# A change to a kernel

A Trainium2 kernel in raw Bass. Each change is traced through the code before it is run; then its result is given, and at the end why.

## The inputs

From the reference program:

~~~python
D_MODEL = 1024
BATCH = 1
SEQ = 256
DEPTH = 2
HEAD_DIM = 64
MIX_WIDTH = D_MODEL
DIFF_WIDTH = MIX_WIDTH // 2
MOBA_WIDTH = MIX_WIDTH - DIFF_WIDTH
DIFF_HEADS = DIFF_WIDTH // (2 * HEAD_DIM)
DIFF_V_DIM = 2 * HEAD_DIM
MOBA_HEADS = MOBA_WIDTH // HEAD_DIM
PROJ_WIDTH = 3 * DIFF_WIDTH + 3 * MOBA_WIDTH
N_BIAS_HEADS = DIFF_HEADS + MOBA_HEADS
D_FF = ((8 * D_MODEL // 3 + 127) // 128) * 128
CONV_WIDTH = 3
DIFF_Q_BLOCK = 128
MOBA_BLOCK = 256
MOBA_TOPK = 3
MOBA_Q_CHUNK = 64
REL_BUCKETS = 32
REL_MAX_EXACT = REL_BUCKETS // 2
REL_MAX_DISTANCE = 1024
NORM_EPS = 1e-6
GRID_W = 64
CTX_LEN = 256
CONV_W = 1024
CONV_K = 3
N_HEADS = 8
N_KV_HEADS = 2
HEAD_DIM_2 = 128
GROUP = N_HEADS // N_KV_HEADS
Q_BLOCK = 128
ROPE_THETA = 10000.0
ROPE_AXIS_DIM = HEAD_DIM_2 // 2
ROPE_PAIRS = ROPE_AXIS_DIM // 2
ATTN_SCALE = HEAD_DIM_2 ** -0.5
GLA_HEADS = 4
GLA_DK = D_MODEL // 2
GLA_DV = D_MODEL
GLA_DKH = GLA_DK // GLA_HEADS
GLA_DVH = GLA_DV // GLA_HEADS
GLA_RANK = 16
def setup_inputs(seed=0):
    out = dict(first_inputs(seed))
    for name, value in second_inputs(seed + 1).items():
        if name != "x":
            out[name + "_2"] = value
    return out
def setup_inputs(seed=0):
    import zlib
    import numpy as np
    out = dict(_drawn_inputs(seed))
    spreads = {}
    factors = {'qk_norm_g': 3.873,
     'diff_subln_g': 4.694,
     'ln_ffn_g': 3.244,
     'conv_b': 3.219,
     'g_post_2': 16.659,
     'q_norm_g_2': 33.803,
     'k_norm_g_2': 30.843,
     'b_decay_fwd_2': 21.482,
     'b_decay_bwd_2': 8.0,
     'gla_norm_g_2': 32.101,
     'b_gate_2': 8.0}
    for name, (base, spread) in spreads.items():
        noise = np.random.default_rng([zlib.crc32(name.encode()), seed]).standard_normal(out[name].shape)
        drawn = base * np.exp(spread * noise) if base else spread * noise
        out[name] = __import__('jax').numpy.asarray(drawn.astype(out[name].dtype))
    for name, factor in factors.items():
        out[name] = (out[name] * factor).astype(out[name].dtype)
    return out
~~~

## The kernel

This version passes the check below. Parts that the changes do not touch are left out, as marked.

~~~python
import concourse.bass as bass
from concourse import mybir
import math
from itertools import chain
import numpy as np
F32 = mybir.dt.float32
F32R = mybir.dt.float32r
U8 = mybir.dt.uint8
I32 = mybir.dt.int32
ALU = mybir.AluOpType
ACT = mybir.ActivationFunctionType
AX = mybir.AxisListType
ADD, SUB, MUL, MAX, MIN = ALU.add, ALU.subtract, ALU.mult, ALU.max, ALU.min
# ... lines 14 to 56 left out
        self.eng, self.met, self.last = eng, {}, None
        self.counts = isinstance(eng, Counter)
    def tick(self, signal, *names):
        signal.n += signal.step
        for name in names:
            signal.at[name] = signal.n
        self.last = (signal, signal.n)
        return signal.sem, signal.step
    def free(self, bank, name):
        self.last = (bank, bank.at[name])
        return bank.sem, 1
    def wait_ge(self, signal, name):
        value = name if isinstance(name, int) else signal.at.get(name, 1) if self.counts else signal.at[name]
        if self.met.get(id(signal), 0) < value:
            self.met[id(signal)] = value
            self.eng.wait_ge(signal.sem, value)
# ... lines 73 to 105 left out
class Schedule:
    def __init__(self, order):
        self.order, self.used, self.steps, self.use = order, [], [], {}
        self.free, self.let_at, self.uses = [True] * 8, [0] * 8, [[] for _ in range(8)]
        self.loads = self.splits = self.nsplit = self.gets = 0
# ... lines 111 to 115 left out
    def add(self, *step):
        self.steps.append(step)
    def take(self, ring, name):
        b = min((b for b in ring if self.free[b]), key=lambda b: self.let_at[b])
        self.free[b] = False
        self.use[name] = (b, len(self.uses[b]) + 1, self.uses[b][-1] if self.uses[b] else None)
        self.uses[b].append(name)
        return name
    def give(self, name):
        b = self.use[name][0]
        assert self.uses[b][-1] == name
        self.free[b] = True
        self.let_at[b] = max(self.let_at) + 1
# ... lines 129 to 140 left out
    def split_upto(self, n, later=False):
        while self.order is not None and self.splits <= n and self.splits < len(self.order):
            u = self.splits
            self.load_upto(u + NR - 1)
            if u not in self.loaded:
                break
            if self.order[u][3] == "split":
                q = self.nsplit % NS
                if q in self.held:
                    break
                self.held.add(q)
                eng = "pool" if self.split_on[self.nsplit % len(self.split_on)] else "dve"
                self.nsplit += 1
                self.ready[u] = (q, eng)
                self.slot_before[u] = self.slots[q]
                self.slots[q] = u
                self.off_raw.add(u)
                self.add("split", u)
                self.pending.append(u)
            self.splits += 1
        if not later:
            self.lows()
    def get_w(self, name, idx, cols=1024, kind="split"):
        self.used.append((name, idx, cols, kind))
        u = self.gets
        self.gets += 1
        if self.order is not None:
            assert self.order[u] == (name, idx, cols, kind)
            self.lows()
            self.split_upto(min(u + NS + 1, self.limit), self.later)
# ... lines 171 to 180 left out
    def group_n(self, key, name, g, tiles, ring, src, by_tile=False, ahead=PF, cut=False, made=()):
        for t in tiles:
            self.take(ring, key + (t,))
        if by_tile:
            us = [self.get_w(name, g * 4 + u) for u in range(4)]
            for t in tiles:
                at = 0
                if cut and t == tiles[-1]:
                    at = 2
                    self.add("gn_tile", key, t, us[:at], src, True, 0)
# ... lines 191 to 193 left out
                self.add("gn_tile", key, t, us[at:], src, t == tiles[-1], at)
                if t == tiles[-1]:
                    for u in us[at:]:
                        self.put_w(u)
                    if ahead:
                        self.split_upto(self.gets - 1 + ahead)
                yield t
            return
        for i in range(4):
            u = self.next_made(made) if made else self.get_w(name, g * 4 + i)
            self.add("gn", key, i, u, tiles, src)
            self.put_w(u)
            yield
    def norm(self, tag, ring, side=(), ahead=0):
        side = iter(side)
        self.add("stats", tag)
# ... lines 210 to 214 left out
    def norm_late(self, tag, ring, side=(), ahead=0):
# ... lines 216 to 220 left out
        self.add("stats", tag)
        drain(side)
    def norm_between(self, tag, ada_ring, units):
        self.limit = self.gets + len(units) - 1
# ... lines 225 to 229 left out
        self.load_upto(self.gets + NR - 1)
# ... lines 231 to 234 left out
        self.split_upto(self.gets)
        self.add("stats", tag)
        return made
    def norm_filled(self, tag, ada_ring, units):
        self.limit = self.gets + len(units) - 1
        made = [self.get_w(*unit) for unit in units]
        self.add("stats", tag)
# ... lines 242 to 244 left out
        for n, _ in enumerate(self.fill(1)):
            if n == 4:
                self.load_upto(self.gets + NR - 1)
# ... lines 248 to 252 left out
        self.split_upto(self.gets)
        return made
    def next_made(self, made):
        self.split_upto(self.gets + NS)
        return made.pop(0)
    def products(self, tag, ring, first=None):
# ... lines 259 to 307 left out
    def qkv(self, l, made=()):
        pend = None
        for sec in range(6):
            for i, _ in enumerate(self.group_n(("qkv", l, sec), f"w_in{l}", sec, (0, 1), LO4, (f"a{l}",),
# ... lines 312 to 317 left out
                if (i, sec) == (2, 2):
                    self.limit = 1 << 30
                    self.split_upto(self.gets + NS)
# ... lines 321 to 330 left out
                if i == 0 and sec == 5:
                    self.limit = self.splits
                    self.split_upto(self.limit)
                if i == 0 and pend in (1, 3):
                    self.qk_scale(l, pend)
                if i == 1 and sec == 5:
# ... lines 337 to 339 left out
                    self.split_upto(self.gets + NS)
# ... lines 341 to 353 left out
            if ends is not None:
                self.add("y_sq", l, ends[2])
            if u in us:
                n = self.take((4, 5), ("sc", l, u))
                self.add("scores", l, u)
                self.give(n)
            if u - 1 in us:
                self.add("probs", l, u - 1)
            if ends is not None:
                self.add("y", l, ends[2])
                self.give(ends)
                ends = None
            if u - LT in turned:
                n = self.take((4, 5), ("tr", l, u - LT))
                self.add("turn", l, u - LT)
                self.give(n)
            if u - LV in turned:
                v = u - LV
                i, per = (v % 8 // 2 % 2, 2) if v < 8 else (v % 4, 4)
                n = ("pv", l, v // 4)
                if i == 0:
                    self.take((6, 7), n)
                self.add("values", l, v)
                if i == per - 1:
                    ends = n
                    if u == us[-1] + LV:
                        self.add("y_sq", l, n[2])
                        self.add("y", l, n[2])
                        self.give(n)
            yield
    def y_turn(self, l, k2):
        n = self.take((4, 5), ("yT", l, k2))
        self.add("y_turn", l, k2)
        self.give(n)
    def begin(self):
        ring = (2, 3, 4, 5, 6)
        self.load_upto(0)
        self.add("start2")
        turned = self.products("a0", ring, self.take(ring, ("prod", "a0", 0)))
        self.add("warm_one", ("prod", "a0", 0), 5)
        for unit in range(2):
            next(turned)
            next(turned)
            self.limit = unit
# ... lines 398 to 404 stand in the diff
    def begun(self, turned):
        self.limit = 2
        self.split_upto(2)
        drain(turned)
        yield
        self.limit = 3
        self.split_upto(3)
        self.add("bias")
        self.add("bias_rows")
        self.give(("bias",))
        self.add("bias_back")
        yield
        self.limit = 1 << 30
        self.add("stats", "a0")
        yield
        yield
    def block1(self, l):
        if l:
            made = self.norm_between("a1", (3,), [("w_in1", i) for i in range(2)])
        else:
            made, turned = (), self.begin()
        if l:
            self.add("mark", f"qkv{l}")
        rows, heads = self.qkv(l, made), self.attn1(l, range(16))
        for n, _ in enumerate(rows):
            if n < 4 and l == 0:
                next(turned)
            if n == 4:
                if l == 0:
                    self.add("cs")
                self.add("lam", l)
            if n == FIRST - 1:
                self.later = True
                if l == 0:
                    self.add("picks")
                self.add("mark", f"attn{l}")
            if n in BESIDE:
                next(heads)
            if n == EARLY_Y:
                self.y_turn(l, 0)
        out = [self.group_n(("wo", l, g), f"w_out{l}", g, (0, 1), LO4, ("Y", l)) for g in range(2)]
        for unit in range(4):
            if unit == 2:
                self.later = False
                self.lows()
            for g in range(2):
                next(out[g])
                if unit == 3:
                    for t in range(2):
                        self.add("res1", l, g, t)
                        self.give(("wo", l, g, t))
                for step in BEHIND[2 * unit + g]:
                    if step:
                        self.y_turn(l, step)
                    else:
                        next(heads)
        drain(heads)
        made = self.norm_filled(f"f{l}", (7,), [(f"w_up{l}", i) for i in (0, FF_TILES, 1)])
        self.ada_ring = (3,)
        for t in range(2):
            for g in range(2):
                self.take((4 + 2 * t + g,), ("dn", l, t, g))
        self.add("mark", f"ffn{l}")
        for j in range(FF_TILES + 2):
            if l == 0 and 2 <= j < 20:
                next(self.ada)
            if l == 1 and 6 <= j < 22:
                if j % 2 == 0:
                    turned = self.take(LO4, ("prod", "c0", (j - 6) // 2))
                self.add("prod_half", "c0", (j - 6) // 2, j % 2)
            if j < FF_TILES:
                n = self.take(LO4 if l else (0, 1, 2), ("up", l, j))
                for side in range(2):
# ... lines 478 to 483 stand in the diff
                self.add("ctx_in")
# ... lines 485 to 496 stand in the diff
            if j == 3 and l == 1:
                self.add("rope", 0)
            if j >= 2:
                u = self.get_w(f"w_down{l}", j - 2)
                self.add("down", l, j - 2, u)
                self.put_w(u)
        for t in range(2):
            for g in range(2):
                self.add("res2", l, t, g)
                self.give(("dn", l, t, g))
    def gla_queries(self, l, src, first=0):
        for ft in range(first, 4):
            u = self.get_w(f"wgq{l}", ft)
            n = self.take(LOW6 if l else ALL8, ("gq", l, ft))
            self.add("gq", l, ft, u, src)
            self.put_w(u)
            self.give(n)
            yield
    def decays(self, l, s, ring):
        self.add("mark", f"gla{l}{s}")
        for i in range(4):
            self.take(ring, ("gd", l, s, i))
            self.add("gdec", l, s, i)
        yield
        self.add("gdec2", l, s)
        yield GAPS[l][0]
        self.add("gln", l, s)
        for i in range(4):
            self.give(("gd", l, s, i))
        yield GAPS[l][1]
        self.add("gexp", l, s)
        yield
    def doubling(self, l, s, ring):
        full = gla_full(s, l)
        if full:
            self.take(ring, ("gp", l, s, -1, 0))
            self.add("gprod", l, s, -1)
            yield LEAD[l][s]
        for j in range(SPANS + full):
            if full and j < SPANS:
                for hp in level_parts(j):
                    self.take(ring, ("gp", l, s, j, hp))
            if full:
# ... lines 540 to 613 left out
            yield
    def heads(self, l, which, tl):
        for t in tl:
            self.add("head_sum", l, which, t)
            yield
        self.add("head_rs", l, which)
        for t in tl:
            self.add("head_norm", l, which, t)
            self.give(self.head_bank(l, which, t))
            yield
        for h in range(2 if which == "kv" else 4):
            n = self.take(LO4, ("hT", l, which, h))
            self.add("head_turn", l, which, h)
            self.give(n)
            yield
    def heads_first(self, H, tlist):
        l = 0
        out_a = self.branch_out(l, 0, LO4)
        side = self.heads(l, "kv", (0, 1, 2, 3))
        weave(out_a, side, RB[0], BO[0])
        while any(not self.free[self.use[("kv", l, t)][0]] for t in range(4)):
            next(side)
        weave(self.group_n(("q", l, 0), f"wq{l}", 0, tlist, HI4, H), side, 1)
        side = self.heads(l, "q0", tlist)
        weave(out_a, side, RB[1], BO[1])
        while any(not self.free[self.use[("q", l, 0, t)][0]] for t in tlist):
            next(side)
        weave(self.group_n(("q", l, 1), f"wq{l}", 1, tlist, HI4, H), side, 1)
        side = self.heads(l, "q1", tlist)
        weave(out_a, side, RB[2], BO[2])
        weave(out_a, self.attn2(l, HI4, side), RB[3])
    def heads_last(self, H):
        l = 1
        banks = [0, 1]
        out_a = self.branch_out(l, 0, banks)
        def rows(which, tl):
            for t in tl:
                self.add("head_sum", l, which, t)
            yield
            self.add("head_rs", l, which)
            yield
            for t in tl:
                self.add("head_norm", l, which, t)
# ... lines 657 to 666 stand in the diff
            next(norms)
            weave(out_a, norms, 1, OUTS[i])
            if i < 2:
                weave(self.group_n(("q", l, i), f"wq{l}", i, (0, 1), HI4 if i else (2, 3), H), norms)
                drain(turns(which, LO4))
            if i == 1:
                banks += [2, 3]
        weave(out_a, self.attn2(l, HI4, turns("q1", LO4)), 3)
    def head_bank(self, l, which, t):
        return ("kv", l, t) if which == "kv" else ("q", l, int(which[1]), t)
    def branch_out(self, l, bi, ring):
        def gate(ft):
            u = self.get_w(f"wmg{l}", bi * 8 + ft)
            n = self.take(ring, ("mg", l, bi, ft))
            self.add("gate", l, bi, ft, u)
            self.put_w(u)
            self.give(n)
            if bi == 2 and ft == 7:
                for kt in range(6):
                    self.add("split_s", l, kt)
        def branch(ft):
            u = self.get_w(f"wbr{l}", bi * 8 + ft)
            n = self.take(ring, ("br", l, bi, ft))
            self.add("branch", l, bi, ft, u)
            self.put_w(u)
            self.give(n)
        todo = [(step, ft) for ft in range(8) for step in (gate, branch)]
        if bi:
            todo[1], todo[2] = todo[2], todo[1]
        for step, ft in todo:
            step(ft)
            yield
    def attn2(self, l, ring, before):
        yield from before
        self.add("mark", f"attn2{l}")
        n = len(jobs2(l))
        for j in range(n + 4):
            if j < n:
                b = self.take(ring, ("s2", l, j))
                self.add("scores2", l, j)
                self.give(b)
            if 0 <= j - 1 < n:
                self.add("probs2", l, j - 1)
# ... lines 710 to 737 left out
    def gate_rows(self, l, ring):
        self.add("gate_col", l)
        yield
        for s in range(1 if l else 2):
            for hf in range(2):
                yield
                n = self.take(ring, ("gr", l, s, hf))
# ... lines 745 to 747 left out
    def block2(self, l):
        last = l == 1
        tlist = (0, 1) if last else (0, 1, 2, 3)
        H = ("x1", "c1") if last else ("x0", "c0")
# ... lines 752 to 754 left out
        if not last:
            self.later = True
            self.add("wdec", l)
            self.limit = self.gets + EARLY - 1
# ... lines 759 to 765 left out
            self.split_upto(self.gets)
# ... lines 767 to 769 left out
        for ft, u in enumerate(early):
            self.add("gk_mm", l, ft, u, 0)
            self.put_w(u)
            self.split_upto(self.gets + ft + 1)
# ... lines 774 to 810 left out
        if not last:
            self.add("mark", "tables")
            self.add("tables", 1)
        more = iter(()) if last else self.ada_ve(HI4)
        weave(self.branch_out(l, 1, LO4), more, 1, 17)
        self.gate_z(l, "c", LO4)
        if not last:
            self.add("rope", 1)
        self.add("mark", f"rows{l}")
        def both(a, b):
            while True:
                x, y = next(a, 0), next(b, 0)
                if x == 0 and y == 0:
                    return
                yield
        rows = self.gate_rows(l, HI4)
        weave(self.branch_out(l, 2, LO4), chain((None,) * 4, rows) if last else both(rows, more), 1)
        self.add("mark", f"sum{l}")
        self.add("x_back", l)
        for kt in (6, 7):
            self.add("split_s", l, kt)
        for g in range(2):
            ring = ALL8 if last else (LO4, HI4)[g]
            for t in self.group_n(("w2", l, g), f"wo2{l}", g, tlist, ring, ("AB", l, "s"), g == 1, last * PF, not last):
                if g == 1 and t is None:
                    turned = self.between()
                elif g == 1 and (last or t < 2):
                    self.x_out(l, t)
            if g == 0:
                for t in tlist:
                    self.add("x_half", l, t)
                    self.give(("w2", l, 0, t))
        if not last:
            self.limit = self.gets
            self.queries_between(turned)
            self.limit = 1 << 30
            for ft, _ in enumerate(self.gla_queries(1, ("x1",), 1), 1):
                if ft == 1:
                    self.add("spill2")
                if ft == 2:
                    drain(self.products("c1", LOW6))
    def between(self):
        self.add("stats", "x1")
        self.split_upto(self.gets)
        self.x_out(0, 2)
# ... lines 856 to 861 stand in the diff
        u = self.get_w("wgq1", 0)
        n = self.take(LOW6, ("gq", 1, 0))
        for kt in range(4):
            next(turned)
            if kt == 0:
                self.x_out(0, 3)
            for at in ((0, 2), (2, 4), (4, 5), (5, 6))[kt:kt + 1]:
                self.add("gq_part", 1, 0, u, src, at)
        self.limit = u + 2
        self.split_upto(u + 2)
        self.add("gq", 1, 0, u, src, 6)
        self.put_w(u)
        self.give(n)
        self.split_upto(self.gets + 1)
        self.add("stats", "c1")
        self.add("wdec", 1)
    def x_out(self, l, t):
        self.add("x_out", l, t)
        self.give(("w2", l, 1, t))
    def run(self):
        self.ada = self.ada_te()
        self.add("start")
        self.take((7,), ("bias",))
        for l in range(2):
            self.block1(l)
        for l in range(2):
            self.block2(l)
        self.add("finish")
def jobs2(l):
    return [(s, h, t) for s in ((0,) if l else (0, 1)) for h in range(8) for t in range(2)]
SIGNALS = ("mm",
           "hi", "const_act", "norm_act", "qkv_act", "soft_act", "ffn_act", "gla_act", "branch_act", "attn_act",
           "out_act",
           "lo_dve", "const_dve", "norm_dve", "qkv_dve", "soft_dve", "ffn_dve", "gla_dve", "branch_dve", "attn_dve",
           "out_dve",
           "lo_pool", "norm_pool", "ffn_pool", "gla_pool", "branch_pool")
DMAS = ("raw0", "raw1", "raw2", "raw3", "raw4", "ada0", "ada1", "ada2", "x_in0", "x_in1", "par", "par2", "strips", "lamr", "const", "ctx", "bias",
        "table", "spill0", "spill1", "wdec", "x_back", "out")
class Common:
    def __init__(self, sb, banks, args, out, sched, signals, reads):
        self.sb, self.banks, self.args, self.out, self.sched = sb, banks, args, out, sched
        self.signals, self.reads, self.marks = signals, reads, {}
    def P(self, name):
        return self.banks[self.sched.use[name][0]]
    def read(self, name):
        return self.reads[self.sched.use[name][0]], name
# ... lines 908 to 925 left out
        for engine in engines:
# ... lines 927 to 929 left out
    def rows_ready(self, lane, tag, t, half=1):
# ... lines 931 to 935 left out
        elif tag == "c0":
# ... lines 937 to 946 left out
NORMS = {"a0": (0, 1), "f0": (0, 1), "a1": (0, 1), "c0": (2, 3), "f1": (0, 1), "x0": (0, 1), "x1": (0, 1),
         "c1": (2, 3)}
NORM_BEFORE = {"f0": "a0", "a1": "f0", "f1": "a1", "c0": "f1", "x0": "c0", "x1": "x0", "c1": "x1"}
def norm_tiles(sb, tag):
    if tag in ("x0", "x1", "c1"):
        o = 2 if tag == "c1" else 0
        return sb["AFX" if o else "JUNK"], sb["DG2"][:, o:o + 2, :], 0 if tag == "x0" else 1
    return sb["XN1"], sb["DG1"], 0
def mod_tile(sb, tag):
    return sb[{"x0": "HV", "c0": "XN1", "x1": "HV", "c1": "HV1"}[tag]]
KF, QB, QF, KB = range(4)
SCAN = ("pe", "act", "dve")
def tensor_program(pe, k):
    T, sb, sched, s = pe.eng, k.sb, k.sched, k.signals
    mm = s["mm"]
# ... lines 962 to 964 left out
        before = sched.use[name][2]
# ... lines 966 to 969 left out
        raw, hi, lo, eng = k.slot(u)
# ... lines 971 to 987 left out
    def turned(o, hi, lo, src, n0, n1, kts=range(8)):
# ... lines 989 to 1008 left out
    def gn(key, i, u, tiles, src):
        hi, lo = halves(u)
        for t in tiles:
            P = bank(key + (t,))
            m = straight(P, t, i, hi, lo, src)
            names = [("w", u)] if t == tiles[-1] else []
            names += [key + (t,)] if i == 3 else []
            if names:
                m.then_inc(*pe.tick(mm, *names))
    def gn_tile(key, t, us, src, last, at):
        P = bank(key + (t,))
        for i, u in enumerate(us, at):
            hi, lo = halves(u)
            m = straight(P, t, i, hi, lo, src)
            names = ([("w", u)] if last else []) + ([key + (t,)] if i == 3 else [])
# ... lines 1024 to 1026 left out
        P = bank(name)
        for _ in range(n):
            T.matmul(P[:, 0:128], IDENT, IDENT, start=True, stop=True)
    def warm_one(name, n):
        P = bank(name)
# ... lines 1032 to 1036 left out
        P = k.P(name) if i else bank(name)
# ... lines 1038 to 1046 left out
        P = bank(name)
# ... lines 1048 to 1062 left out
    def ada_mm(g, i, u):
        raw, _, _, _ = k.slot(u)
        P = bank(("ada", g))
        pe.wait_ge(s["const_dve"], "wide")
        pe.wait_ge(s[f"raw{u % NR}"], ("u", u))
        for j in range(2):
            for half in range(2):
                p0, c0 = (2 * j + half) * 32, j * 512 + half * 256
                m = T.matmul(P[p0:p0 + 32, 0:256], sb["CSP"][:, 2 * i + j, :], raw[:, c0:c0 + 256],
# ... lines 1072 to 1074 left out
        P = k.P(("ada", g))
# ... lines 1076 to 1082 left out
        P = bank(("adv", g, st))
# ... lines 1084 to 1088 left out
        P = bank(("bias",))
# ... lines 1090 to 1094 left out
        P = bank(name)
# ... lines 1096 to 1105 left out
        P = bank(("sc", l, u))
# ... lines 1107 to 1114 left out
        P = bank(("tr", l, u))
# ... lines 1116 to 1119 left out
    def values(l, u):
        fam, w = u // 8, prob_slot(u)
        h, dv, per = (u // 2, 128, 2) if fam == 0 else (u % 8, 64, 4)
        c0, i = fam * 512 + h * dv, h % per
        P = bank(("pv", l, u // 4))
# ... lines 1125 to 1130 left out
        T.matmul(o[:, i, 0, :], PT[:, w, 0:128], VN[:, 0, c0:c0 + dv], start=True, stop=True)
        T.matmul(o[:, i, 1, :], PT[:, w, 128:256], VN[:, 0, c0:c0 + dv], start=True, stop=False)
        T.matmul(o[:, i, 1, :], PT[:, w, 256:384], VN[:, 1, c0:c0 + dv], start=False, stop=True).then_inc(
            *pe.tick(mm, ("va", l, u)))
    def y_turn(l, k2):
        P = bank(("yT", l, k2))
# ... lines 1137 to 1143 left out
        P = bank(("up", l, j))
        hi, lo = halves(u)
# ... lines 1146 to 1148 left out
        hi, lo = halves(u)
# ... lines 1150 to 1164 left out
        P = bank(("wr", l))
# ... lines 1166 to 1171 left out
    def gk_mm(l, ft, u, st):
        src = ("x1", "c1") if l else ("x0", "c0")
        if st != 0:
            bank(("gk", l, ft))
        P = k.P(("gk", l, ft))
# ... lines 1177 to 1184 left out
        P = bank(("gq", l, ft)) if kts[0] == 0 else k.P(("gq", l, ft))
# ... lines 1186 to 1188 left out
        P = k.P(("gq", l, ft)) if at else bank(("gq", l, ft))
# ... lines 1190 to 1192 left out
        P = bank(("gd", l, st, i))
# ... lines 1194 to 1202 left out
    def gprod(l, st, j):
# ... lines 1204 to 1225 left out
        P, n = k.P(("gp", l, st, j, 0)), max(h, BLOCK)
        for a in range(8):
            hd, at = a // 2, a % 2 * 128
            for g in range(128 // n):
# ... lines 1230 to 1236 left out
                else:
                    c0 = hd * 256 + at + (g ^ 1) * n
                    rows = GW[:, QB if g % 2 else QF, c0:c0 + n]
# ... lines 1240 to 1244 left out
        P = bank(("ke", l, i))
# ... lines 1246 to 1253 left out
        P = bank(("st", l, i))
# ... lines 1255 to 1265 left out
        P = bank(("go", l, st, h))
# ... lines 1267 to 1285 left out
    def ba_mm(l, ft, nm, u, part):
        NT = 256 if l else 512
        P = bank(("ba", l, ft, nm))
        m = turned(P[:, 0:NT], *halves(u), ("x1", "c1") if l else ("x0", "c0"), 0, NT,
# ... lines 1290 to 1294 left out
        P = bank(("hT", l, which, h))
# ... lines 1296 to 1300 left out
    def gate(l, bi, ft, u):
        NT = 256 if l else 512
        P = bank(("mg", l, bi, ft))
        m = turned(P[:, 0:NT], *halves(u), ("x1", "c1") if l else ("x0", "c0"), 0, NT)
# ... lines 1305 to 1307 left out
        P = bank(("br", l, bi, ft))
# ... lines 1309 to 1314 left out
        P = bank(("s2", l, j))
# ... lines 1316 to 1321 left out
        P = bank(("t2", l, j))
# ... lines 1323 to 1329 left out
        P = bank(("o2", l, j // 2))
# ... lines 1331 to 1337 left out
    def z(l, w, ft, u):
        NT = 256 if l else 512
        P = bank(("z", l, w, ft))
        m = turned(P[:, 0:NT], *halves(u), ("x1", "c1") if l else ("x0", "c0"), 0, NT)
# ... lines 1342 to 1344 left out
        P = bank(("og", l, ft))
# ... lines 1346 to 1350 left out
    def gate_row(l, st, hf):
        P = bank(("gr", l, st, hf))
# ... lines 1353 to 1355 left out
        m.then_inc(*pe.tick(mm, ("gr", l, st, hf)))
    does = {"gn": gn, "gn_tile": gn_tile, "warm": warm, "warm_one": warm_one, "prod": prod, "prod_half": prod_half, "ada_mm": ada_mm, "ada_turn": ada_turn, "adv_end": adv_end,
# ... lines 1358 to 1372 left out
def norm_before(lane, k, tag):
# ... lines 1374 to 1389 left out
    if p == "c0":
# ... lines 1391 to 1401 left out
def mod_before(lane, k, tag, kt):
# ... lines 1403 to 1408 left out
    elif tag == "c0":
# ... lines 1410 to 1419 left out
def scalar_program(act, k):
    A, sb, sched, s, par = act.eng, k.sb, k.sched, k.signals, k.par
    mm = s["mm"]
# ... lines 1423 to 1442 left out
        raw, hi, _, _ = k.slot(u)
        before = sched.slot_before[u]
# ... lines 1445 to 1447 left out
        A.activation(hi, raw, ACT.Copy, scale=1.0).then_inc(*act.tick(s["hi"], ("u", u)))
# ... lines 1449 to 1461 left out
    def stats(tag):
# ... lines 1463 to 1476 left out
        P = k.P(name)
# ... lines 1478 to 1533 left out
        before = prob_slot_before(u)
# ... lines 1535 to 1556 left out
        P, C, i = k.P(("up", l, j)), sb["FC"], j % 2
# ... lines 1558 to 1579 left out
    def tables(l):
        if l:
            k.past(act, "tables")
# ... lines 1583 to 1714 left out
    def gsq(l, st, t):
        k.past(act, f"gla{l}{st}")
        if st == 0 and gla_full(1, l):
            act.wait_ge(s["gla_dve"], ("gr", l, 1))
        act.wait_ge(s["gla_pool"], ("at", l, 0))
        for h in range(4):
            act.wait_ge(*k.read(("go", l, st, h)))
            act.wait_ge(*act.last)
            A.activation(sb["SQ2"][:, :], sb["GV"][:, st * 2 + t, h * 256:(h + 1) * 256], ACT.Square, scale=1.0,
                         accum_out=sb["GSS"][:, 0, t * 4 + h:t * 4 + h + 1]).then_inc(
# ... lines 1725 to 1759 left out
        P = k.P(name)
# ... lines 1761 to 1837 left out
    def gate_row(l, st, hf):
        name = ("gr", l, st, hf)
        act.wait_ge(mm, name)
        k.past(act, f"rows{l}")
        A.activation(sb["GB"][:, st, hf * 512:(hf + 1) * 512], k.P(name)[:, :], ACT.Copy, scale=1.0).then_inc(
# ... lines 1843 to 1849 left out
    def x_square(l, g, t):
# ... lines 1851 to 1853 left out
        A.activation(sb["ZB"][:, g, :], k.P(("w2", l, g, t))[:, :], ACT.Square, scale=1.0,
                     accum_out=sb["GSS"][:, g, t:t + 1]).then_inc(*act.tick(s["out_act"], ("g", l, g, t)))
# ... lines 1856 to 1859 left out
    does = {"start": start, "cs": cs, "lam": lam, "split": split, "ada_row": ada_row, "adv_load": adv_load, "stats": stats, "scale": scale,
            "prod": prod, "prod_out": prod, "v_copy": v_copy, "qk_sums": qk_sums, "qk_turn": qk_turn, "scores": scores, "turn": turn1,
            "y_sq": y_sq, "y_turn": y_turn, "up": up, "tables": tables, "spill_ctx": spill_ctx, "spill_x": spill_x,
# ... lines 1863 to 1872 left out
def head_sum_before(l, which, t):
    if t:
        return which, t - 1
    return {"kv": None, "q0": ("kv", 3), "q1": ("q0", 1 if l else 3)}[which]
def vector_program(dve, k):
    W, sb, sched, s, par = dve.eng, k.sb, k.sched, k.signals, k.par
    mm = s["mm"]
# ... lines 1880 to 1898 left out
        W.scalar_tensor_tensor(out=t, in0=t, scalar=-10 / 3, in1=t, op0=ADD, op1=MUL).then_inc(*dve.tick(signal))
        dve.wait_ge(*dve.last)
        W.scalar_tensor_tensor(out=y, in0=t, scalar=5.0, in1=y, op0=ADD, op1=MUL).then_inc(*dve.tick(signal))
# ... lines 1902 to 1904 left out
        W.scalar_tensor_tensor(out=t, in0=t, scalar=-0.5 * c ** 2, in1=x, op0=MUL, op1=MUL).then_inc(
            *dve.tick(signal))
        dve.wait_ge(*dve.last)
        W.scalar_tensor_tensor(out=dst, in0=t, scalar=1.5, in1=y, op0=ADD, op1=MUL).then_inc(
            *dve.tick(signal, name))
# ... lines 1910 to 1913 left out
        W.scalar_tensor_tensor(out=CS[:, 1, :], in0=CS[:, 0, :], scalar=1.0, in1=par("c", 0, 16), op0=ADD,
                               op1=MUL).then_inc(*dve.tick(s["const_dve"]))
# ... lines 1916 to 1922 left out
        c, I = s["const_dve"], sb["IDENT"]
# ... lines 1924 to 1952 left out
        raw, hi, lo, eng = k.slot(u)
        if eng != "dve":
            return
        before = sched.slot_before[u]
# ... lines 1957 to 1965 left out
        P = k.P(("ada", g))
# ... lines 1967 to 1989 left out
                    W.tensor_scalar(a, wj, m, None, MUL).then_inc(*dve.tick(s["out_dve"], *name))
# ... lines 1991 to 2000 left out
        W.tensor_reduce(out=V(MT[:, 1, 4 * g:4 * g + 1, st], [2, 4]),
                        in_=k.P(name)[:, :].rearrange("p (a n) -> p a n", a=4), axis=AX.X, op=ADD,
                        negate=None).then_inc(*dve.free(*k.read(name)))
# ... lines 2004 to 2010 left out
        W.scalar_tensor_tensor(out=sb["GP"][:, 1, :, :], in0=MT[:, 1, 8:16, :], scalar=1.0,
                               in1=V(par("g_pre", 8, 8), [1, 8], [0, 2]), op0=ADD, op1=MUL).then_inc(
            *dve.tick(s["const_dve"], ("mod", 1)))
    def stats(tag):
# ... lines 2015 to 2020 left out
        W.scalar_tensor_tensor(out=junk[:, i, :], in0=x, scalar=1.0, in1=x, op0=MUL, op1=MUL,
                               accum_out=sb["SS"][:, t:t + 1]).then_inc(*dve.tick(n, ("sq", tag)))
# ... lines 2023 to 2039 left out
        P = k.P(name)
# ... lines 2041 to 2123 left out
        W.scalar_tensor_tensor(out=R[:, 3, o:o + 2], in0=R[:, 2, o:o + 2], scalar=sb["SM"][:, 5:6],
                               in1=R[:, 1, o - 2:o], op0=MUL, op1=MUL).then_inc(*dve.tick(v))
# ... lines 2126 to 2144 left out
        W.tensor_reduce(out=sb["QSY"][:, 0, 0:4], in_=sb["SQY"][:, :].rearrange("p (g d) -> p g d", d=128), axis=AX.X,
                        op=ADD, negate=None).then_inc(*dve.tick(v, ("ys", l, g)))
# ... lines 2147 to 2163 left out
        W.scalar_tensor_tensor(out=ol, in0=k.P(name)[:, :].rearrange("p (f n) -> p f n", f=2),
                               scalar=sb["SM"][:, 8:9] if k2 < 2 else 1.0, in1=oh.bitcast(F32), op0=MUL,
                               op1=SUB).then_inc(*dve.free(*k.read(name)))
# ... lines 2167 to 2172 left out
        P, C, i, f = k.P(("up", l, j)), sb["FC"], j % 2, s["ffn_dve"]
# ... lines 2174 to 2186 left out
        W.scalar_tensor_tensor(out=th, in0=th, scalar=1.0, in1=C[:, i, 0, :], op0=ADD, op1=MUL).then_inc(
            *dve.tick(f))
        dve.wait_ge(*dve.last)
        dve.wait_ge(*k.read(("up", l, j)))
        W.scalar_tensor_tensor(out=th, in0=th, scalar=0.5, in1=C[:, i, 1, :], op0=MUL, op1=MUL).then_inc(
            *dve.tick(f, ("f", l, j)))
# ... lines 2193 to 2215 left out
        c, P = slice(32, 64), k.P(("wr", l))
# ... lines 2217 to 2302 left out
    def gnorm(l, st):
        GSS = sb["GSS"]
# ... lines 2305 to 2308 left out
        rsqrt(s["gla_dve"], ("gr", l, st), GSS[:, 1, 0:8], GSS[:, 0, 0:8], 1.0 / 256, 8)
# ... lines 2310 to 2338 left out
        W.scalar_tensor_tensor(out=cv, in0=k.P(name)[:, 0:NT], scalar=0.5, in1=cv, op0=MUL, op1=MUL).then_inc(
            *dve.free(*k.read(name)))
# ... lines 2341 to 2360 left out
    def head_sum(l, which, t):
        n = 2 if which == "kv" else 4
        dve.wait_ge(s["attn_act"], ("hs", l, which, t))
        W.tensor_reduce(out=sb["GSS"][:, 0, t * n:t * n + n],
                        in_=sb["SQ3"][:, 0:n * 128].rearrange("p (h d) -> p h d", d=128), axis=AX.X, op=ADD,
                        negate=None).then_inc(*dve.tick(s["attn_dve"], ("hs", l, which, t)))
    def head_rs(l, which):
        n = 8 if l and which != "kv" else 8 if which == "kv" else 16
        dve.wait_ge(*dve.last)
        rsqrt(s["attn_dve"], ("hr", l, which), sb["GSS"][:, 1, 0:n], sb["GSS"][:, 0, 0:n], 1.0 / 128, n)
    def head_norm(l, which, t):
# ... lines 2372 to 2379 left out
        else:
            dve.wait_ge(mm, ("hT", l, *{"q0": ("kv", 1), "q1": ("q0", 3)}[which]))
        W.tensor_tensor(q3, k.P(name)[:, 0:n * 128].rearrange("p (h d) -> p h d", d=128),
                        V(sb["GSS"][:, 1, t * n:t * n + 1], [1, n], [0, 128]), MUL).then_inc(
# ... lines 2384 to 2430 left out
        dve.wait_ge(s["branch_act"], ("zt", l, w, ft))
        W.scalar_tensor_tensor(out=zb, in0=zb, scalar=1.0, in1=k.P(name)[:, 0:NT], op0=ADD, op1=MUL).then_inc(
            *dve.free(*k.read(name)))
    def zb(l, ft):
        NT = 256 if l else 512
        v = sb["ZB"][:, ft % 2, 0:NT]
        dve.wait_ge(*k.read(("z", l, "b", ft)))
        for j in range(1, len(jobs2(l)), 2):
            dve.wait_ge(*k.read(("o2", l, j // 2)))
        W.scalar_tensor_tensor(out=v, in0=v, scalar=0.5, in1=sb["QT"][:, ft, 0:NT], op0=MUL, op1=MUL).then_inc(
            *dve.tick(s["branch_dve"], ("zv", l, ft)))
    def zc(l, ft):
        NT = 256 if l else 512
        v = sb["ZB"][:, ft % 2, 0:NT]
        dve.wait_ge(*k.read(("z", l, "c", ft)))
        W.tensor_scalar(v, v, 0.5, None, MUL).then_inc(*dve.tick(s["branch_dve"]))
        dve.wait_ge(*dve.last)
        dve.wait_ge(mm, ("og", l, ft))
        W.scalar_tensor_tensor(out=v, in0=k.P(("og", l, ft))[:, 0:NT], scalar=par("glag", l * 2 + ft % 2), in1=v,
                               op0=MUL, op1=MUL).then_inc(*dve.free(*k.read(("og", l, ft))))
    def split_z(l, w, ft):
        if not low_by_pool(l, w, ft):
            split_low(l, w, ft, sb["ZB"][:, ft % 2, 0:256 if l else 512])
    def gate_col(l):
        k.past(dve, f"rows{l}")
        dve.wait_ge(s["const_dve"], ("mod", l))
        for g in () if l else (4, 5):
            dve.wait_ge(*k.read(("ada", g)))
        for st in range(1 if l else 2):
            W.tensor_tensor(sb["GC"][:, st, :], MT[:, l, 16:24, st], par("g_post", l * 8, 8), MUL).then_inc(
                *dve.tick(s["branch_dve"], ("gc", l, st)))
    def split_s(l, kt):
        NT = 256 if l else 512
        dve.wait_ge(s["branch_act"], ("h", l, "s", kt))
        W.scalar_tensor_tensor(out=HL[:, kt, 0:NT], in0=sb["S"][:, kt, 0:NT], scalar=0.5,
                               in1=HH[:, kt, 0:NT].bitcast(F32), op0=MUL, op1=SUB).then_inc(
            *dve.tick(s["branch_dve"], ("l", l, "s", kt)))
    def x_half(l, t):
        dve.wait_ge(s["out_act"], ("g", l, 0, t))
        k.past(dve, f"sum{l}")
        dve.wait_ge(*k.read(("gr", l, t // 2, 0)))
        W.tensor_tensor(sb["XS"][:, t, 0:512], k.P(("w2", l, 0, t))[:, :], sb["GB"][:, t // 2, 0:512], MUL).then_inc(
            *dve.free(*k.read(("w2", l, 0, t))))
# ... lines 2474 to 2494 stand in the diff
            "probs": probs, "y": y, "y_turn": y_turn, "res1": res1, "up": up, "rope": rope, "res2": res2,
            "rank": rank, "gdec2": gdec2, "gln": gln, "ginit": ginit, "gwiden": gwiden,
            "keep": keep, "gnorm": gnorm, "ba_x": ba_x, "ba_b": ba_b, "ba_z": ba_z, "split_a": split_a, "head_sum": head_sum,
            "head_rs": head_rs, "head_norm": head_norm, "gate_bias": gate_bias, "branch": branch,
            "scores2": scores2, "probs2": probs2, "z": z, "zb": zb, "zc": zc, "split_z": split_z,
            "gate_col": gate_col, "split_s": split_s, "x_half": x_half, "x_out": x_out}
    for step, *a in sched.steps:
        if step == "mark":
            k.mark(a[0], "dve", dve)
        elif step in does:
            does[step](*a)
def pool_program(pool, k):
    G, sb, sched, s = pool.eng, k.sb, k.sched, k.signals
    mm = s["mm"]
    HH, HL = sb["HTH"], sb["HTL"]
    def start():
        for o, i in ((sb["OH"][0:32, 0:384], "onehot"), (sb["RB"][0:32, 0:12], "rel_bias"),
                     (sb["MROW"][0:12, 0:384], "maskrow")):
            G.dma_start(o, k.args[i]).then_inc(*pool.tick(s["strips"]))
        G.memset(sb["QP1"][0:64, :, :], 0.0).then_inc(*pool.tick(s["gla_pool"]))
        pool.wait_ge(s["raw2"], ("u", 2))
        G.dma_start(sb["LAMR"][:, :], k.args["lamr"]).then_inc(*pool.tick(s["lamr"]))
    def qk_turn(l, sec, half):
        if sec % 3:
            return
        base = sec // 3 * 4 + half * 2
        pool.wait_ge(*k.read(("qkf", l, sec, half)))
        k.past(pool, f"qkv{l}", ("pe",))
        G.tensor_copy(sb["QP1"][64:128, base:base + 2, :], sb["QP0"][64:128, base:base + 2, :]).then_inc(
            *pool.tick(s["gla_pool"], ("qm", l, sec, half)))
        pool.wait_ge(s["gla_pool"], ("qm", l, sec, half))
        G.memset(sb["QP0"][64:128, base:base + 2, :], 0.0).then_inc(
            *pool.tick(s["gla_pool"], ("qp", l, sec, half)))
    def consts():
        k.past(pool, "ffn0")
        G.dma_start(sb["TRI"][:, :], k.args["tri"]).then_inc(*pool.tick(s["const"]))
        G.dma_start(sb["MASKF"][:, 0:len(LEVELS) * BLOCK], k.args["mask"]).then_inc(*pool.tick(s["const"]))
    def ctx_in():
        G.dma_start(sb["XS"][:, 2:4, :], k.args["ctx"][0, :, :].rearrange("(t p) d -> p t d", p=128)).then_inc(
            *pool.tick(s["ctx"]))
    def split(u):
        raw, hi, lo, eng = k.slot(u)
        if eng != "pool":
# ... lines 2538 to 2583 left out
    def gnorm(l, st):
        pool.wait_ge(s["gla_dve"], ("gr", l, st))
        for t in range(2):
            v = V(sb["GV"][:, st * 2 + t, 0:1], [256, 4], [1, 256])
            G.tensor_tensor(v, v, V(sb["GSS"][:, 1, t * 4:t * 4 + 1], [1, 4], [0, 256]), MUL).then_inc(
# ... lines 2589 to 2613 left out
    def x_back(l):
# ... lines 2615 to 2617 left out
        G.dma_start(sb["AFX"][:, 0:n, :], k.args["xscr"][0, 0:n * 128, :].rearrange("(t p) d -> p t d", p=128)
# ... lines 2619 to 2662 left out
def build(nc, args, out):
# ... lines 2664 to 2690 left out
    o = m.put("GSS", o, [128, 2, 16])
    o = m.put("SSO", o, [128, 2, 4])
# ... lines 2693 to 2714 left out
    m.put("GB", g + 16384, [128, 2, 1024])
    m.put("DG", g + 16384 + 8192, [128, 4, 128])
    a = m.put("AF", v, [128, 8, 512])
    m.put("AFX", v, [128, 4, 1024])
# ... lines 2719 to 2898 left out
~~~

## The check

Each version is built for the chip and then run in the instruction-level simulator with its race detector on. The run must end, and the outputs must be finite and agree with the reference within bounds. A version can fail by a data race, a semaphore race, a deadlock, NaN or inf, wrong values, a read of memory that it has not written, or a refusal by the build. The simulator fills memory that was never written with NaN and refuses most reads of bytes that still belong to an earlier tile. The race detector takes semaphore waits and drains, with what follows from them, as order. Queue order serves between TensorE's matmuls and transposes, except in the row-tile case below; on another engine it does not order a compute instruction's write after an earlier compute instruction's read, whatever the distance. It also counts as data races, when nothing orders them, two engines on one PSUM bank and 32-partition quadrant, reads included; two matmuls from different row tiles of one tiling mode into one bank and quadrant; and two Pool instructions in which different Q7 cores both read or both write the same 16 partitions, the cores being counted from each operand's start partition. A wait on an engine's compute instruction covers its earlier compute instructions. Most reads of SBUF or PSUM bytes last written under another tensor's name are refused, padding included.

## Change 1, to the kernel above

~~~diff
--- before.py
+++ after.py
@@ -398,7 +398,7 @@
             self.split_upto(unit)
         fifth = self.take(ring, ("prod", "a0", 4))
         self.give(fifth)
-        self.add("warm_one", fifth, 5)
+        self.add("warm_one", fifth, 3)
         next(turned)
         next(turned)
         return self.begun(turned)
@@ -478,6 +478,10 @@
                     u = self.next_made(made) if made else self.get_w(f"w_up{l}", side * FF_TILES + j)
                     self.add("up_mm", l, j, side, u)
                     self.put_w(u)
+                if j == 3 and l == 0:
+                    self.add("tables", 0)
+                if j == 4 and l == 1:
+                    self.add("stats", "c0")
                 self.add("up", l, j)
                 self.give(n)
             if j == 1 and l == 0:
@@ -485,12 +489,8 @@
                 self.add("consts")
             if j == 5 and l == 0:
                 self.add("mask")
-            if j == 3 and l == 0:
-                self.add("tables", 0)
             if j == 6 and l == 0:
                 self.add("spill_ctx")
-            if j == 4 and l == 1:
-                self.add("stats", "c0")
             if 7 <= j < 23 and l == 1 and j % 2:
                 self.add("prod_out", "c0", (j - 7) // 2)
                 self.give(turned)
@@ -657,10 +657,13 @@
                 self.give(self.head_bank(l, which, t))
                 yield
         def turns(which, ring):
+            newest = max((b for b in ring if self.free[b]), key=lambda b: self.let_at[b])
             for h in range(2 if which == "kv" else 4):
                 n = self.take(ring, ("hT", l, which, h))
                 self.add("head_turn", l, which, h)
                 self.give(n)
+                if which == "q1":
+                    self.let_at[newest] = max(self.let_at) + 1
                 yield
         for i, which in enumerate(("kv", "q0", "q1")):
             norms = rows(which, (0, 1) if i else (0, 1, 2, 3))
@@ -856,6 +859,7 @@
         turned = self.products("x1", LOW6)
         for _ in range(4):
             next(turned)
+        self.split_upto(self.gets + 1)
         return turned
     def queries_between(self, turned):
         src = ("x1",)
@@ -2474,21 +2478,23 @@
     def x_out(l, t):
         o, x, GSS, SSO, GB = s["out_dve"], sb["XS"][:, t, :], sb["GSS"], sb["SSO"], sb["GB"]
         name = ("w2", l, 1, t)
+        dve.wait_ge(mm, name)
+        dve.wait_ge(*k.read(("gr", l, t // 2, 1)))
+        W.tensor_tensor(x[:, 512:1024], k.P(name)[:, :], GB[:, t // 2, 512:1024], MUL).then_inc(
+            *dve.tick(o, ("xg", l, t)))
         dve.wait_ge(s["out_act"], ("g", l, 1, t))
-        W.tensor_tensor(SSO[:, 0, t:t + 1], GSS[:, 0, t:t + 1], GSS[:, 1, t:t + 1], ADD).then_inc(*dve.tick(o))
-        dve.wait_ge(*dve.last)
+        dve.wait_ge(o, ("xg", l, t))
+        W.tensor_tensor(SSO[:, 0, t:t + 1], GSS[:, 0, t:t + 1], GSS[:, 1, t:t + 1], ADD).then_inc(
+            *dve.free(*k.read(name)))
+        dve.wait_ge(*k.read(name))
         rsqrt(o, ("xr", l, t), SSO[:, 1, t:t + 1], SSO[:, 0, t:t + 1], 1.0 / 1024, 1)
         dve.wait_ge(o, ("xr", l, t))
         dve.wait_ge(*k.read(("w2", l, 0, t)))
-        dve.wait_ge(*k.read(("gr", l, t // 2, 1)))
         dve.wait_ge(s["x_back"], 16 * (l + 1))
-        W.scalar_tensor_tensor(out=x[:, 512:1024], in0=k.P(name)[:, :], scalar=SSO[:, 1, t:t + 1],
-                               in1=GB[:, t // 2, 512:1024], op0=MUL, op1=MUL).then_inc(*dve.free(*k.read(name)))
         W.scalar_tensor_tensor(out=x[:, 0:512], in0=x[:, 0:512], scalar=SSO[:, 1, t:t + 1],
                                in1=sb["AFX"][:, t, 0:512], op0=MUL, op1=ADD).then_inc(*dve.tick(o, ("xa", l, t)))
-        dve.wait_ge(*k.read(name))
-        W.tensor_tensor(x[:, 512:1024], x[:, 512:1024], sb["AFX"][:, t, 512:1024], ADD).then_inc(
-            *dve.tick(o, ("x", l, t)))
+        W.scalar_tensor_tensor(out=x[:, 512:1024], in0=x[:, 512:1024], scalar=SSO[:, 1, t:t + 1],
+                               in1=sb["AFX"][:, t, 512:1024], op0=MUL, op1=ADD).then_inc(*dve.tick(o, ("x", l, t)))
     does = {"start": start, "cs": cs, "lam": lam, "split_low": split, "ada_turn": ada_turn, "adv": adv, "adv_end": adv_end,
             "adv_fin": adv_fin, "stats": stats, "scale": scale, "prod": prod, "prod_out": prod, "bias_rows": bias_rows, "mask": mask, "picks": picks,
             "qk_scale": qk_scale, "qk_sums": qk_sums, "scores": scores,
~~~

### Trace

1. The diff, in its own order.
- `begin`: `warm_one` on `("prod","a0",4)` runs 3 warm matmuls, not 5.
- `block1`: `tables` for l=0 at j=3, and `stats` `c0` for l=1 at j=4, move ahead of `up` and `give(n)` of the same j.
- `turns` in `heads_last`: `newest` is chosen, and for `q1` its `let_at` is pushed up after each turn. This touches bank choice in LO4.
- `between`: one more `split_upto(self.gets + 1)` before `return turned`.
- `x_out` on DVE: the PSUM read of `("w2", l, 1, t)` moves first, behind `mm` and `gr`. The bank's free moves to the SSO add, and the last two operations fuse. It touches XS, SSO, GSS, GB, AFX, that bank, and `out_dve`.

2. `warm_one`. The body of the warm loop is partly unprinted. The neighbour `warm` writes `P[:, 0:128]` with `start=True, stop=True` n times. The bank is taken through `take`, given, and used by name. A change from 5 to 3 alters only how many repeated writes land. If the increment sits on the last of them, it is one increment either way. This closes as far as the printed lines go.

3. `tables`/`stats` order. Could the move let a lane wait on something that comes later?
- At j=3, l=0 the sequence becomes `take up`, `up_mm` side 0, `up_mm` side 1, `tables 0`, `up 3`. ACT runs tables and then the `up` activation.
- ACT's visible line for tables is `if l: k.past(act, "tables")`, which is skipped for l=0.
- At j=4, l=1, `stats c0` goes before `up 4` on its lanes. In the old order it came after `up 4` and before `down 2`.
- A cycle would need `stats c0` to wait on `up 4` or on a product of it. `norm_before` for p == "c0" is unprinted. `NORM_BEFORE["c0"]` is `f1`, whose scaled rows were made before the ffn mark. A context load is issued by Pool in `ctx_in`, early in l=0, and the norm spans tiles 2 and 3.
- No printed line has `stats c0` waiting on `up 4`. The deciding lines are left out, so no fault is shown.

4. `turns`. When is `newest` computed? At the first `next`, the `max` runs over free banks of LO4. An empty set would raise, but `take` on the next line needs a free bank from the same ring too.
- With which="kv", `let_at` stays as before, and `newest` is unused.
- With "q1", h=0: say LO4 is all free with let_at 10, 11, 12, 13, so newest is bank 3. `take` picks bank 0 and `give` sets it to 14 (if the maximum over all eight was 13). Then `let_at[3]` becomes 15. For h=1, bank 1 is taken and given at 16, and bank 3 becomes 17. For h=2, bank 2 is taken. For h=3, bank 0 (let_at 14) is the least.
- So bank 3 is avoided. Every choice still goes through `self.free[b]`, and `use[name]` records the predecessor in that bank, which `bank(name)` consults. If another ring user holds the newest bank, only its age changes, while `free` stays False. The assert in `give` on `uses[b][-1]` is unaffected.

5. `between`. Does the extra `split_upto(self.gets + 1)` overrun a held slot? The loop breaks on `if q in self.held`, and on `u not in self.loaded`. It runs after four products of `x1`.
- `get_w("wgq1", 0)` follows in `queries_between`, where `self.limit = self.gets` was set by `block2` after `between`. A split made early has its unit in `pending`, and `lows()` is called at the end of `split_upto` because `later` is False.
- `slot_before[u]` is recorded for the split. An earlier split changes the position in each lane, not the wait it takes. No cycle is visible here.

6. `x_out`, the names first. `("xg", l, t)` is ticked on `o` = `out_dve` by the multiply and waited for by `dve.wait_ge(o, ("xg", l, t))`. It is recorded before the wait.
- `dve.free(*k.read(name))` sets `last` and yields an increment of 1 on the bank's read semaphore. It now rides on the SSO add, a DVE instruction that starts after both `out_act` `("g", l, 1, t)` and xg have been waited for. So the bank is released only after both readers are done. The next user of the bank is safe.
- SSO: the add is followed by `dve.wait_ge(*k.read(name))`, then `rsqrt` reads `SSO[:, 0, t]`. That replaces `dve.last` correctly.
- x[:, 512:1024] is written by xg, waited for, and read in place by the last operation. The final value is (P·GB)·r + AFX, equal to the old (P·r·GB) + AFX up to rounding.
- Operands: the multiply has one PSUM and one SBUF input, and the last operation has SBUF inputs with a [P,1] scalar. Both are legal.

7. `x_out`, the first PSUM access. The old order was `dve.wait_ge(s["out_act"], ("g", l, 1, t))` first, then the bank read. The new one is `dve.wait_ge(mm, name)`, `dve.wait_ge(*k.read(("gr", l, t // 2, 1)))`, then `W.tensor_tensor(x[:, 512:1024], k.P(name)[:, :], ...)`. What else reads that bank?
- ACT's `x_square`: `A.activation(sb["ZB"][:, g, :], k.P(("w2", l, g, t))[:, :], ACT.Square, ...)`, ticking `out_act` `("g", l, g, t)`. For g=1 it reads all 128 partitions and 512 columns, the very bank of `("w2", l, 1, t)`.
- Take l=0, t=0. PE finishes `("w2",0,1,0)` and ticks `mm`. DVE's two waits are met by PE's tick and by the free of ACT's earlier gate row `("gr",0,0,1)`. Neither follows ACT's Square on this tile.
- Could ACT wait for DVE instead? Its waits before the Square are on unprinted lines which the diff does not touch, so they cannot name `xg`, a key that did not exist before. The only DVE ticks in `x_out` of this tile were formerly after the Square, so waiting on one of them would have deadlocked the passing code.
- So the DVE read and ACT read of one bank, all four quadrants, have no order in either direction.

8. Does read against read matter? The check counts two engines on one PSUM bank and quadrant as a data race, reads included. The Trainium skill's PSUM page states the same for the chip: ScalarE reading with VectorE reading one bank and quadrant raises a collision, and colliding readers mostly get wrong data.
- Middle trip l=0, t=2, called from `between`: again `mm` and `("gr",0,1,1)` only. Last trip l=1, t=1: `mm` and `("gr",1,0,1)`. Each has the same gap.
- The later `dve.wait_ge(s["out_act"], ...)` guards the SSO add, not the multiply.

9. Weighing. The scheduler moves and the warm count show no fault in printed lines. The unordered pair in step 7 depends on no timing, since no wait connects the two reads, and it recurs for every tile of both layers. The first failure expected is a data race on the PSUM bank of `("w2", 0, 1, 0)`, between ACT's Square and DVE's multiply.

Verdict before the run: it fails with a data race (chance of passing: 5 in 100).

### Result

The version failed with a data race.

~~~text
PsumBankConflict: PSUM bank conflict (core 0): DVE READ(pb7) and the earlier Activation READ(pb7) both use PSUM bank 7, partitions 0-31, and nothing orders them: the earlier instruction is Activation instruction #1058 and engine DVE is only synchronized with Activation instructions through #1057.
Prior Instruction I-4027 : ACT Activation wait:S[hi]>=329 out=[dt.float32@ZB_113_set+512:[[1024, 128], [1, 512]], dt.float32@GSS_65_set+16:[[32, 128], [1, 1]]] in=[dt.float32@pb7_set:[[512, 128], [1, 512]], 0, 1, 0] func=ActivationFunctionType.Square  update:S[out_act]++1
Current Instruction I-8822 : DVE TensorTensor wait:S[read4]>=82 out=[dt.float32@XS_73_set+512:[[4096, 128], [1, 512]]] in=[dt.float32@pb7_set:[[512, 128], [1, 512]], dt.float32@GB_87_set+512:[[2048, 128], [1, 512]]] op=AluOpType.mult  update:S[out_dve]++1
~~~

## Trying a fix

Step 7. Offsets +512 (XS, GB) and +16 (GSS) mean tile 0, g=1. Activation #1058 is the Square, whose own wait is hi>=329; DVE's read4>=82 is likely the gate-row wait and reaches only #1057. The existing `out_act` wait must precede the multiply.

~~~diff
--- before.py
+++ after.py
@@ -2481,7 +2481,7 @@
         dve.wait_ge(mm, name)
         dve.wait_ge(*k.read(("gr", l, t // 2, 1)))
+        dve.wait_ge(s["out_act"], ("g", l, 1, t))
         W.tensor_tensor(x[:, 512:1024], k.P(name)[:, :], GB[:, t // 2, 512:1024], MUL).then_inc(
             *dve.tick(o, ("xg", l, t)))
-        dve.wait_ge(s["out_act"], ("g", l, 1, t))
         dve.wait_ge(o, ("xg", l, t))
         W.tensor_tensor(SSO[:, 0, t:t + 1], GSS[:, 0, t:t + 1], GSS[:, 1, t:t + 1], ADD).then_inc(
~~~

The Square's own tick now precedes every DVE read of the bank, for each tile and both layers. No count changes, and that wait already stood first in the passing version, so no cycle arises. The remaining risks are the multiply writing the upper half of XS before the `x_back` wait, which `x_half` already does for the lower half, and the moved scheduler steps, whose deciding lines are left out. Chance of passing: 86 in 100.

The patched version passed the check.

The pass confirms the order from Square to multiply in the simulator; the patched version was not run on a chip. It cures the fault, giving up the multiply's overlap with the Square but keeping the bank's early release and the scale folded into the last operation. "must precede the multiply" is too strong: the Square waiting for `xg` would also order them. "reaches only #1057" misreads the message, whose #1057 covers DVE's waits together. No hunk was tested alone.

## Why change 1 failed

The rule comes from the stated check: two engines on one PSUM bank and quadrant need an order, reads included. The Trainium skill's PSUM page agrees: if the reads overlap on a chip, the run ends with an error status and colliding readers mostly get wrong data. Before the change, `dve.wait_ge(s["out_act"], ("g", l, 1, t))` stood at the head of `x_out`, ahead of the bank read.

The trace in hindsight. Steps 7 and 8 decided it: the first set "DVE's two waits" against ACT's Square and found no order, and the second supplied the rule for two reads. The message does not print the layer, so l=0 stays likely.

Step 1's "the last two operations fuse" is false. Both versions write the upper half of `x` with two operations and the lower half with one; the scale by `SSO[:, 1, t:t + 1]` moves from the operation that reads the bank to the final add.

Step 4's ages recount correctly: 14, 15, 16, 17, then bank 2 at 18 and bank 3 at 19, leaving bank 0 least.

Steps 2, 3 and 5 rested on left-out lines. In step 5, "`later` is False" holds: it is the parameter of `split_upto`, whose default the new call keeps, so `self.lows()` runs whatever `self.later` holds. The patched version keeps all the schedule edits and the warm count and passes, which settles those doubts for the simulator, taken together. The gap at the other tiles traced in step 8, t=2 of l=0 and t=1 of l=1, was not run to a message.

To carry over. When a PSUM access is moved above a wait on another engine's semaphore, list every other engine that reads or writes the same bank and quadrants, and check that each such access is still ordered with the moved one, in either direction; a wait on the matmul does not order another engine's read that comes after that matmul.
